# A change to a kernel

A Trainium2 kernel in raw Bass. Each change is traced through the code before it is run; then its result is given, and at the end why.

## The inputs

From the reference program:

~~~python
D_MODEL = 1024
BATCH = 1
SEQ = 1024
DEPTH = 1
DEC_BATCH = 8
DEC_SEQ = 4
PAST_LEN = 1024
PAGE_SIZE = 128
A_HEAD_DIM = 64
A_WIDTH = D_MODEL // 2
A_HEADS = A_WIDTH // A_HEAD_DIM
A_GROUPS = 2
A_HPG = A_HEADS // A_GROUPS
A_STATE = 64
A_CONV = 4
A_CONV_DIM = A_WIDTH + 2 * A_GROUPS * A_STATE
A_CHUNK = 128
B_CH = 16
B_WIDTH = D_MODEL // 2
B_GROUPS = B_WIDTH // B_CH
B_STATE = 64
C_HEAD_DIM = 64
C_WIDTH = D_MODEL // 2
C_HEADS = C_WIDTH // C_HEAD_DIM
C_KV_HEADS = 2
C_GQA = C_HEADS // C_KV_HEADS
C_KV_WIDTH = C_KV_HEADS * C_HEAD_DIM
WINDOW = 128
REL_BUCKETS = 32
REL_MAX_DIST = 128
D_FF = -(-8 * D_MODEL // (3 * 256)) * 256
N_BRANCH = 3
EPS = 1e-6
OFF_Z = 0
OFF_XBC = OFF_Z + A_WIDTH
OFF_DT = OFF_XBC + A_CONV_DIM
OFF_U = OFF_DT + A_HEADS
OFF_Q = OFF_U + B_WIDTH
OFF_K = OFF_Q + C_WIDTH
OFF_V = OFF_K + C_KV_WIDTH
OFF_GATE = OFF_V + C_KV_WIDTH
IN_COLS = OFF_GATE + N_BRANCH * D_MODEL
kernel_name = 'hybrid_ssd_s5_swa_step'
~~~

The reference program's inputs, by name, type and shape:

~~~text
x_prompt: float32 [1, 1024, 1024]
x_sample: float32 [8, 4, 1024]
state_ssd: float32 [1, 8, 8, 64, 64]
state_conv: float32 [1, 8, 3, 768]
state_s5_re: float32 [1, 8, 32, 64]
state_s5_im: float32 [1, 8, 32, 64]
cache_k: float32 [1, 8, 128, 2, 64]
cache_v: float32 [1, 8, 128, 2, 64]
norm1_w: float32 [1, 1024]
w_in: float32 [1, 1024, 5640]
conv_w: float32 [1, 4, 768]
conv_b: float32 [1, 768]
ssd_a_log: float32 [1, 8]
ssd_dt_bias: float32 [1, 8]
ssd_d: float32 [1, 8]
ssd_norm_w: float32 [1, 512]
s5_lam_re: float32 [1, 32, 64]
s5_lam_im: float32 [1, 32, 64]
s5_log_dt: float32 [1, 32]
s5_b_re: float32 [1, 32, 64, 16]
s5_b_im: float32 [1, 32, 64, 16]
s5_c_re: float32 [1, 32, 16, 64]
s5_c_im: float32 [1, 32, 16, 64]
s5_d: float32 [1, 32, 16]
s5_w_glu: float32 [1, 512, 1024]
attn_sinks: float32 [1, 8]
w_br_a: float32 [1, 512, 1024]
w_br_b: float32 [1, 512, 1024]
w_br_c: float32 [1, 512, 1024]
w_out: float32 [1, 1024, 1024]
norm2_w: float32 [1, 1024]
w_ffn_up: float32 [1, 1024, 5632]
w_ffn_down: float32 [1, 2816, 1024]
rel_bias: float32 [32, 8]
final_norm_w: float32 [1024]
~~~

## The kernel

This version passes the check below. Parts that the changes do not touch are left out, as marked.

~~~python
from contextlib import ExitStack
import math
import numpy as np
import concourse.bass as bass
from concourse import mybir
F32 = mybir.dt.float32
F32R = mybir.dt.float32r
BF16 = mybir.dt.bfloat16
ACT = mybir.ActivationFunctionType
ALU = mybir.AluOpType
AX = mybir.AxisListType
P = 128
D = 1024
SEQ = 1024
NSEQ, DSEQ = 8, 4
SMP = NSEQ * DSEQ
T = SEQ + SMP
KD = D // P
NBLK = SEQ // P
SUB = 8
CH = SEQ // SUB
CB = P // SUB
# ... lines 23 to 26 left out
CHUNKS = [(0, 384), (384, 384), (768, T - 768)]
# ... lines 28 to 34 left out
UNIT0, TILE0, TILE_END = {}, {}, []
_u = _m = 0
for _name, _n, _per in STAGES:
    UNIT0[_name], TILE0[_name] = _u, _m
# ... lines 39 to 55 left out
PCOL = {}
def _fields():
    at = 0
# ... lines 59 to 67 left out
def shape_constants():
# ... lines 69 to 71 left out
    ts, bs = js // NSEQ, js % NSEQ
# ... lines 73 to 84 left out
    half, ck = np.arange(2)[None, :, None, None], np.arange(CB)[None, None, None, :]
# ... lines 86 to 96 left out
def build(nc, io):
# ... lines 98 to 102 left out
    ps_all = top.enter_context(nc.psum_tensor("ps", [P, 8, 512], F32))
    acc = [ps_all[:, n, :] for n in range(3)]
    bank = [ps_all[:, n, :] for n in range(8)]
    def sb(stack, name, shape, dt=F32):
        return stack.enter_context(nc.sbuf_tensor(name, shape, dt))
    def sem(name):
        return top.enter_context(nc.semaphore(name))
    HH = sb(top, "HH", [P, KD, T], F32R)
    HL = sb(top, "HL", [P, KD, T], F32R)
# ... lines 112 to 114 left out
    GT = sb(top, "GT", [P, T])
# ... lines 116 to 120 left out
    def prm(name, a=0, n=None):
        at, width = PCOL[name]
        return PRM[:, at + a:at + (width if n is None else a + n)]
    IDENT = prm("ident")
# ... lines 125 to 133 left out
    p0.close()
    p1 = ExitStack()
    UF = sb(p1, "UF", [P, 4, T])
    p1.close()
    p1 = ExitStack()
# ... lines 139 to 149 left out
    PWA = sb(p1, "PWA", [P, 2, NP, 9])
    PWD = sb(p1, "PWD", [P, 2, NP, 8])
    HST = sb(p1, "HST", [P, 2, 4, YC])
    S0 = sb(p1, "S0", [P, 2, NP, NSEQ])
# ... lines 154 to 160 stand in the diff
    p1.close()
    p1 = ExitStack()
    RT = sb(p1, "RT", [P, 4, 4, CH])
    KI = sb(p1, "KI", [P, 2, 4, CH])
    KSC = sb(p1, "KSC", [P, 2, 4, CH])
    p1.close()
    p2 = ExitStack()
    PU = sb(p2, "PU", [P, 8, T])
    PX = sb(p2, "PX", [P, 12, T])
# ... lines 170 to 175 stand in the diff
    SCV = sb(pc, "SCV", [P, 6, 3, NSEQ])
# ... lines 177 to 183 stand in the diff
    BT = sb(pd, "BT", [P, P])
    ET = sb(pd, "ET", [P, 4, P])
    L = sb(pd, "L", [P, 8, P])
    CD = sb(pd, "CD", [P, 4, P])
    XD = sb(pd, "XD", [P, 512])
# ... lines 189 to 198 stand in the diff
    pz.close()
    pdt.close()
    pt = ExitStack()
    BIAS = sb(pt, "BIAS", [P, 8, 2 * P])
    BIASS = sb(pt, "BIASS", [P, 2, P + DSEQ])
    SB = sb(pt, "SB", [P, 2, 4, 2 * P])
    PT = sb(pt, "PT", [P, 2, 512])
# ... lines 206 to 219 stand in the diff
    GF = sb(p2, "GF", [P, 4, T])
    GGH = sb(p2, "GGH", [P, 4, T], F32R)
    GGL = sb(p2, "GGL", [P, 4, T], F32R)
    GLT = sb(p2, "GLT", [P, 3, 384])
    p2.close()
    p5 = ExitStack()
# ... lines 226 to 230 left out
    SQ5 = sb(p5, "SQ5", [P, T])
    AC5 = sb(p5, "AC5", [P, T])
    RS5 = sb(p5, "RS5", [P, T])
    HF5 = sb(p5, "HF5", [P, 2, 384])
# ... lines 235 to 241 stand in the diff
    N_OUT_TOTAL = 11 + KD
    LF = L[0:SMP, :, :].rearrange("p a b -> p (a b)")
    LS = LF[:, 0:512].rearrange("p (i h q) -> p i h q", i=2, h=8)
    BTM = LF[:, 512:1024].rearrange("p (b d) -> p b d", b=4)
# ... lines 246 to 248 left out
    def conv_finish(dve, stt, i):
        dve.wait_ge(th_ok, i + 1)
        stt(PX[:, i, :], TH[:, i % 2, :], 1.0, CV[:, i % 2, :], ALU.add, ALU.mult).then_inc(xbc_ok, 1)
    def softplus_and_cumsum(dve, do, sync, tt, ts, stt):
        f = lambda i: DTT[:, i, :, :]
# ... lines 254 to 260 left out
        do(ts(f(1), f(0), -1.0, ALU.mult))
# ... lines 262 to 264 left out
        dve.sem_inc(dt_m, 1)
# ... lines 266 to 289 left out
    consts_ok, split_ok = sem("consts_ok"), sem("weights_split")
    acc_done = [sem(f"acc_done{n}") for n in range(3)]
    acc_free = [sem(f"acc_free{n}") for n in range(3)]
# ... lines 293 to 305 left out
    s_gst = dma_sem("gate_stored")
# ... lines 307 to 315 left out
    mm_ok, cd_ok, xd_ok, h_ok = sem("m_ready"), sem("cd_ready"), sem("xd_ready"), sem("state_ready")
    yd_mm, ss_mm, ye_ok = sem("ssd_y_done"), sem("ssd_state_sum"), sem("ssd_y_evicted")
    s_h0, btm_ok = dma_sem("ssd_state_in"), sem("b_by_sequence")
    zt_ok, ya_ok = sem("z_tanh"), sem("y_a_ready")
    s_bias, vt_mm, vt_ok = dma_sem("bias_loaded"), sem("v_transposed"), sem("v_rows_ready")
    at_s, sb_rd, sm_ok, ex_ok, p_ok = (sem("scores_done"), sem("scores_read"), sem("max_ready"), sem("exp_done"),
                                       sem("probs_ready"))
    tp_mm, pt_ok, pv_mm, yc_ok = sem("probs_transposed"), sem("pt_ready"), sem("pv_done"), sem("y_c_ready")
    s_ks, ks_ok, s_vc, vn_mm, vn_ok = (dma_sem("k_cache"), sem("k_all_ready"), dma_sem("v_cache"),
                                       sem("v_new_transposed"), sem("v_new_ready"))
    yh_hi, yh_lo = sem("y_high"), sem("y_low")
    s_gt = [dma_sem(f"gate_loaded{i}") for i in range(2)]
    mix_ok, mx_hi, mx_lo, s_x1 = sem("mix_added"), sem("mix_high"), sem("mix_low"), dma_sem("x_again")
# ... lines 329 to 336 left out
    def blk(a, n):
        return a[:, P * n:P * n + P]
    def as_steps(a, n0, nb):
        return a[:, 0:SEQ].rearrange("p (s n c) -> p n s c", s=SUB, c=CB)[:, n0:n0 + nb]
    def as_blocks(a, nb):
        return a[:, 0:nb * P].rearrange("p (n s c) -> p n s c", s=SUB, c=CB)
    def bc(a, shape):
        return a.broadcast_to(shape)
# ... lines 345 to 351 stand in the diff
                eng.wait_ge(acc_free[n], TILE0[stage] + k + 1)
        return wait
    NORMS = [
        dict(tiles=KD, width=D, src=lambda k: X0[:, k, :], source_ready=x_wait, sq=[SQ[:, 0, :], SQ[:, 1, :]], acc=ACC, root=RS, hf=HF,
             weight="norm1"),
        dict(tiles=4, width=512, src=lambda k: PX[:, k, :], source_ready=ssd_wait, sq=[ZQ, ZR], acc=ZA, root=ZR,
             hf=None, weight="ssd_norm"),
        dict(tiles=KD, width=D, src=lambda k: X1[:, k, :], source_ready=x1_wait("out"), sq=[SQ5, GT], acc=AC5, root=RS5, hf=HF5,
             weight="norm2"),
        dict(tiles=KD, width=D, src=lambda k: X1[:, k, :], source_ready=x1_wait("down3"), sq=[SQ5, GT], acc=AC5, root=RS5, hf=None,
# ... lines 362 to 365 left out
    def norm_sum_act(q):
# ... lines 367 to 373 left out
        for n, (c0, w) in enumerate(CHUNKS):
            nc.scalar.wait_ge(ns_done, 3 * q + n + 1)
            nc.scalar.activation(m["root"][:, c0:c0 + w], bank[3 + n][:, 0:w], ACT.Sqrt, bias=prm("eps"),
                                 scale=1.0 / m["width"]).then_inc(rs_sq, 1)
# ... lines 378 to 383 left out
                dve.tensor_copy(m["acc"][:], m["sq"][0][:]).then_inc(sq_used, 1)
            else:
                dve.wait_ge(sq_used, g)
                dve.tensor_tensor(m["acc"][:], m["acc"][:], m["sq"][k % 2][:], ALU.add).then_inc(sq_used, 1)
        for n, (c0, w) in enumerate(CHUNKS):
# ... lines 389 to 393 left out
        for n, (c0, w) in enumerate(CHUNKS):
            nc.tensor.matmul(bank[3 + n][:, 0:w], prm("ones"), m["acc"][:, c0:c0 + w], start=True,
                             stop=True).then_inc(ns_done, 1)
    def norm_split_dve(q):
        m, dve, b = NORMS[q], nc.vector, HF_BASE[q]
        steps = [(n, k) for n in range(3) for k in range(KD)]
        def low(i):
            n, k = steps[i]
            c0, w = CHUNKS[n]
            dve.wait_ge(h_hi, b + i + 1)
            dve.tensor_tensor(HL[:, k, c0:c0 + w], m["hf"][:, i % 2, 0:w], HH[:, k, c0:c0 + w].bitcast(F32),
                              ALU.subtract).then_inc(h_lo, 1)
        for i, (n, k) in enumerate(steps):
            c0, w = CHUNKS[n]
# ... lines 408 to 410 left out
            dve.scalar_tensor_tensor(m["hf"][:, i % 2, 0:w], m["src"](k)[:, c0:c0 + w], prm(m["weight"], k, 1),
                                     m["root"][:, c0:c0 + w], ALU.mult, ALU.mult).then_inc(hf_done, 1)
# ... lines 413 to 415 left out
    def norm_split_act(q):
        m, b = NORMS[q], HF_BASE[q]
        for i, (n, k) in enumerate([(n, k) for n in range(3) for k in range(KD)]):
            c0, w = CHUNKS[n]
            nc.scalar.wait_ge(hf_done, b + i + 1)
# ... lines 421 to 426 stand in the diff
        sp.dma_start(PRM[:], io["params"]).then_inc(s_par, 16)
        for k in range(KD):
            sp.dma_start(X0[:, k, :], io["x"][k]).then_inc(s_x[k], 16)
        for u in range(2):
            sp.dma_start(WRAW[:, u, :], io["w"][u]).then_inc(s_raw[u], 16)
        sp.dma_start(HOT[:], io["hot"]).then_inc(s_hot, 16)
        sp.dma_start(RTAB[:], io["rtab"]).then_inc(s_hot, 16)
        def weights(i, u, slot):
            sp.wait_ge(split_ok, u - 1)
            sp.dma_start(WRAW[:, slot, :], io["w"][bass.ds(u, 1)].rearrange("a p n -> (a p) n")).then_inc(s_raw[slot], 16)
        with sp.Fori(1, UNITS // 2) as i:
            for slot in range(2):
                weights(i, i * 2 + slot, slot)
        sp.wait_ge(split_ok, UNITS - 2)
        sp.dma_start(WRAW[:, 0, :], io["w"][UNITS - 1]).then_inc(s_raw[0], 16)
        sp.wait_ge(s_out, 16 * N_OUT_TOTAL)
    @block.gpsimd
    def _(pool):
        nc.gpsimd.memset(ZERO[:], 0.0).then_inc(consts_ok, 1)
        pool.wait_ge(s_par, 16)
        nc.gpsimd.tensor_copy(IDB[:], IDENT).then_inc(consts_ok, 1)
# ... lines 448 to 450 left out
        def split(slot, loaded, lows_before, tiles_done):
            pool.wait_ge(s_raw[slot], loaded)
            if tiles_done is not None:
                pool.wait_ge(acc_done[2], tiles_done)
            nc.gpsimd.tensor_tensor(WH[:, slot, :], WRAW[:, slot, :], bc(ZERO[:, 0:1], [P, 1024]),
                                    ALU.add).then_inc(w_hi, 1)
            pool.wait_ge(w_hi, lows_before + 1)
            nc.gpsimd.tensor_tensor(WL[:, slot, :], WRAW[:, slot, :], WH[:, slot, :].bitcast(F32),
                                    ALU.subtract).then_inc(split_ok, 1)
# ... lines 460 to 478 left out
    def _(pe):
        def mm3(out, k, slot, rh, rl, start, stop):
            wh, wl = WH[:, slot, k * P:(k + 1) * P], WL[:, slot, k * P:(k + 1) * P]
# ... lines 482 to 485 left out
        def fence(inst):
            fence_set(inst)
            fence_wait()
        def fence_set(inst):
            inst.then_inc(row_tile, 1)
# ... lines 491 to 498 stand in the diff
                    pe.wait_ge(acc_free[n], no)
                for k in range(nk):
                    last = mm3(acc[n][:, 0:w], koff + k, slot, RH[:, kbase + k, c0:c0 + w], RL[:, kbase + k, c0:c0 + w],
                               k == 0, k == nk - 1)
                last.then_inc(acc_done[n], 1)
        def unit(u, slot, tiles):
            pe.wait_ge(split_ok, u + 1)
            for args, kw in tiles:
                tile(args[0], slot, *args[1:], **kw)
        def gate(g):
            u = (UNIT0["gates1"] + g) if g < 12 else (UNIT0["gates2"] + g - 12)
            no = (TILE0["gates1"] + g) if g < 12 else (TILE0["gates2"] + g - 12)
            unit(u, u % 2, [((no, 0, KD, HH, HL), {})])
        def simple_loop(name, pairs, nk, RH, RL, skip=0, kbase=0, before=None):
            u0, t0 = UNIT0[name] + skip, TILE0[name] + skip
            with pe.Fori(0, pairs) as i:
                for s in range(2):
                    unit(i * 2 + (u0 + s), (u0 + s) % 2, [((i * 2 + (t0 + s), 0, nk, RH, RL, kbase), dict(before=before))])
        pe.wait_ge(s_par, 16)
        norm_sum_pe(0)
        for j in range(4):
            unit(j, j % 2, [((j, 0, KD, HH, HL),
                             dict(before=(lambda n: pe.wait_ge(h_lo, 8 * (n + 1))) if j == 0 else None))])
        pe.wait_ge(s_hot, 32)
        for i in range(18):
            half, q = divmod(i, 9)
# ... lines 525 to 608 left out
        for i in range(4):
            u, no = UNIT0["glu"] + i, TILE0["glu"] + 2 * i
# ... lines 611 to 634 left out
        def ssd_chunk(n):
            smp = n == NBLK
            rows = SMP if smp else P
# ... lines 638 to 695 left out
            else:
                for b in range(NSEQ):
                    if b % 4 == 0:
                        pe.wait_ge(btm_ok, b // 4 + 1)
                    if b >= 2:
                        pe.wait_ge(h_ok, NBLK + b)
# ... lines 702 to 707 left out
                    last.then_inc(ss_mm, 1)
        ssd_setup()
        for n in range(NBLK + 1):
            ssd_chunk(n)
# ... lines 712 to 726 stand in the diff
                last = nc.tensor.matmul(bank[3 + i // 2][:, at + lo:at + 256], blk(PU[64 * kv:64 * kv + 64, 4 + i, :], n),
# ... lines 728 to 803 stand in the diff
        for p, nf in enumerate(FFN_PASSES):
            simple_loop(f"up{p}", nf, KD, HH, HL,
                        before=(lambda n: pe.wait_ge(h_lo, 24 + 8 * (n + 1))) if p == 0 else None)
            ff += nf
# ... lines 808 to 811 left out
    def _(act):
        outs = [0]
        def out_dma(dst, src):
            act.dma_start(dst, src).then_inc(s_out, 16)
            outs[0] += 1
        def outs_landed():
            act.wait_ge(s_out, 16 * outs[0])
        def evict(no, dst):
            for n, (c0, w) in enumerate(CHUNKS):
                act.wait_ge(acc_done[n], no + 1)
                nc.scalar.copy(dst[:, c0:c0 + w], acc[n][:, 0:w]).then_inc(acc_free[n], 1)
        def evicted(no):
            for n in range(3):
                act.wait_ge(acc_free[n], no + 1)
        def gate(g):
            no = (TILE0["gates1"] + g) if g < 12 else (TILE0["gates2"] + g - 12)
            if g >= 1:
                act.wait_ge(s_gst, 16 * g)
            for n, (c0, w) in enumerate(CHUNKS):
                act.wait_ge(acc_done[n], no + 1)
                nc.scalar.activation(GT[:, c0:c0 + w], acc[n][:, 0:w], ACT.Tanh, scale=0.5).then_inc(acc_free[n], 1)
            evicted(no)
            act.dma_start(tscr[g], GT[:]).then_inc(s_gst, 16)
# ... lines 835 to 847 left out
        for i in range(18):
            half, q = divmod(i, 9)
# ... lines 850 to 921 left out
        for i in range(4):
            no = TILE0["glu"] + 2 * i
# ... lines 924 to 931 left out
        for i, dst in enumerate(dests):
# ... lines 933 to 950 left out
        act.dma_start(H0[:], io["h0"]).then_inc(s_h0, 16)
        for n in range(NBLK + 1):
            smp = n == NBLK
            rows = SMP if smp else P
# ... lines 955 to 957 left out
            nc.scalar.copy(BT[0:rows, :], bank[4][0:rows, 0:P]).then_inc(bt_ok, 1)
            act.wait_ge(e_mm, 2 * n + 2)
            if n >= 1:
                act.wait_ge(h_ok, n + 1)
                act.wait_ge(cd_ok, n)
            etf = ET[:].rearrange("p a b -> p (a b)")
            for g in range(2):
                nc.scalar.activation(etf[64 * g:64 * g + 64, 0:4 * rows], bank[5 + g][64 * g:64 * g + 64, 0:4 * rows],
                                     ACT.Exp).then_inc(et_half, 1)
            act.wait_ge(et_half, 2 * n + 2)
            act.sem_inc(et_ok, 1)
            act.wait_ge(m_mm, n + 1)
            if n >= 1:
                act.wait_ge(yd_mm, n)
                act.wait_ge(xd_ok, n)
            for h in range(8):
                dst = LS[:, 0, h, :] if smp else L[:, h, :]
# ... lines 975 to 992 stand in the diff
                act.dma_start(BIAS[s * CB:(s + 1) * CB, :, half * P:half * P + P],
                              bass.AP(tensor=bscr.tensor, offset=(SUB - 1 - s + half * (2 * SUB - 1)) * CB,
                                      ap=[[(2 * SUB - 1) * 2 * CB, CB], [BW, 8], [1, P]])).then_inc(s_bias, 16)
        for r in range(0, P, 16):
            act.dma_start(BIASS[r:r + 16, :, :],
# ... lines 998 to 1058 stand in the diff
                nc.scalar.copy(HH[:, (4, 0, 4)[q] + j, :], src).then_inc(yh_hi, 1)
        def load_gate(t):
            q, j = divmod(t, 8)
# ... lines 1062 to 1078 stand in the diff
            for k in range(KD):
                nc.scalar.copy(HH[:, k, c0:c0 + w], y_dst(k)[:, c0:c0 + w]).then_inc(mx_hi, 1)
        act.wait_ge(mx_lo, 24)
        for k in range(KD):
            act.dma_start(X1[:, k, :], io["x"][k]).then_inc(s_x[k], 16)
# ... lines 1084 to 1086 left out
        for p, nf in enumerate(FFN_PASSES):
            t0 = TILE0[f"up{p}"]
            for f in range(nf):
                no = t0 + 2 * f
                for n, (c0, w) in enumerate(CHUNKS):
                    act.wait_ge(acc_done[n], no + 1)
                    nc.scalar.activation(FS[:, n, 0:w], acc[n][:, 0:w], ACT.Silu).then_inc(acc_free[n], 1)
                if f == 0 and p > 0:
                    act.wait_ge(acc_done[2], t0)
                for n, (c0, w) in enumerate(CHUNKS):
                    act.wait_ge(acc_free[n], no + 2)
                    nc.scalar.copy(FH[:, f, c0:c0 + w], FM[:, n, 0:w]).then_inc(f_hi, 1)
# ... lines 1099 to 1105 left out
    def _(dve):
        count = [0]
        def do(ins):
            ins.then_inc(chain, 1)
            count[0] += 1
        def sync():
            dve.wait_ge(chain, count[0])
        def tt(out, a, b, op=ALU.mult):
            return nc.vector.tensor_tensor(out, a, b, op)
        def ts(out, a, s1, op0, s2=None, op1=None):
            if op1 is None:
                return nc.vector.tensor_scalar(out, a, s1, None, op0)
            return nc.vector.tensor_scalar(out, a, s1, s2, op0, op1)
        def stt(out, a, s, b, op0=ALU.mult, op1=ALU.mult):
            return nc.vector.scalar_tensor_tensor(out=out, in0=a, scalar=s, in1=b, op0=op0, op1=op1)
# ... lines 1121 to 1165 left out
        def unit(re, im):
            do(tt(t4[0], re, re))
            do(tt(t4[1], im, im))
            sync()
            do(tt(t4[0], t4[0], t4[1], ALU.add))
            sync()
            do(ts(t4[0], t4[0], -0.5, ALU.mult, 1.5, ALU.add))
            sync()
            do(tt(re, re, t4[0]))
            do(tt(im, im, t4[0]))
            sync()
# ... lines 1177 to 1320 left out
        for i in range(4):
            no = TILE0["glu"] + 2 * i
# ... lines 1323 to 1374 left out
        for n in range(NBLK + 1):
            smp = n == NBLK
            rows = SMP if smp else P
# ... lines 1378 to 1402 left out
            tt(XD[0:rows].rearrange("p (h d) -> p h d", d=HD), XS[0:rows].rearrange("p (h d) -> p h d", d=HD),
               bc(DE[0:rows, :].unsqueeze(2), [rows, 8, HD])).then_inc(xd_ok, 1)
            for g in range(2):
                cbt = bank[4][0:rows, P + 128 * g:P + 128 * g + rows]
                if smp:
                    last = tt(LS[:, 1, 4 * g:4 * g + 4, :], LS[:, 0, 4 * g:4 * g + 4, :],
                              bc(cbt.unsqueeze(1), [rows, 4, rows]))
# ... lines 1410 to 1413 left out
            dve.sem_inc(mm_ok, 1)
            if not smp:
# ... lines 1416 to 1419 left out
                tt(hn, hn, bank[3][:, 0:256].rearrange("p (k d) -> p k d", d=HD), ALU.add).then_inc(h_ok, 1)
            dve.wait_ge(yd_mm, n + 1)
            for i in range(4):
                xi = PX[:, i, SEQ:T] if smp else blk(PX[:, i, :], n)
# ... lines 1424 to 1429 stand in the diff
            else:
                dve.wait_ge(bt_ok, NBLK + 1)
            tt(BTM, bc(BT[0:SMP, :].unsqueeze(1), [SMP, 4, P]),
               bc(prm("seqmask", 4 * half, 4)[0:SMP, :].unsqueeze(2), [SMP, 4, P])).then_inc(btm_ok, 1)
            for b in range(4 * half, 4 * half + 4):
                etf = ET[:].rearrange("p a b -> p (a b)")[:, 0:4 * SMP].rearrange("p (k q) -> p k q", k=4)
                do(tt(H0[:, b, :, :], H0[:, b, :, :], bc(etf[:, :, SMP - NSEQ + b:SMP - NSEQ + b + 1], [P, 4, HD])))
                sync()
# ... lines 1438 to 1449 stand in the diff
            stt(PX[:, k, :], PX[:, k, :], prm("ssd_norm", k, 1), ZR[:], ALU.mult, ALU.mult).then_inc(yn_ok, 1)
        dve.wait_ge(s_ks, 16)
        nc.vector.tensor_copy(KS[:, :, P:P + DSEQ],
                              PX[:, 6, SEQ:T].rearrange("p (t b) -> p b t", b=NSEQ)).then_inc(ks_ok, 1)
        for d in range(2):
            for i in range(4):
                last = nc.vector.tensor_copy(QS[:, :, 16 * d + 4 * i:16 * d + 4 * i + 4],
# ... lines 1457 to 1478 stand in the diff
                else:
                    last = stt(z[:, 2 * j:2 * j + 2, :], ps, HD ** -0.5, BIAS[:, 4 * kv + 2 * j:4 * kv + 2 * j + 2, :],
                               ALU.mult, ALU.add)
                do(last)
# ... lines 1483 to 1489 stand in the diff
            sync()
            do(ts(m[:, 1, :], m[:, 0, :], -1.0, ALU.mult))
# ... lines 1492 to 1544 stand in the diff
                i += 1
                dve.wait_ge(mx_hi, i)
                tt(HL[:, k, c0:c0 + w], y_dst(k)[:, c0:c0 + w], HH[:, k, c0:c0 + w].bitcast(F32),
                   ALU.subtract).then_inc(mx_lo, 1)
        def add_to_x1(stage):
            for k in range(KD):
                no = TILE0[stage] + k
                if stage == "out":
                    dve.wait_ge(s_x[k], 32)
                for n, (c0, w) in enumerate(CHUNKS):
                    dve.wait_ge(acc_done[n], no + 1)
                    tt(X1[:, k, c0:c0 + w], X1[:, k, c0:c0 + w], acc[n][:, 0:w], ALU.add).then_inc(acc_free[n], 1)
# ... lines 1557 to 1560 left out
        for p, nf in enumerate(FFN_PASSES):
            t0 = TILE0[f"up{p}"]
            for f in range(nf):
                no = t0 + 2 * f
                for n, (c0, w) in enumerate(CHUNKS):
                    dve.wait_ge(acc_done[n], no + 2)
                    dve.wait_ge(acc_free[n], no + 1)
                    if ff > 0:
                        dve.wait_ge(f_lo, 3 * ff - 2 + n)
                    tt(FM[:, n, 0:w], FS[:, n, 0:w], acc[n][:, 0:w]).then_inc(acc_free[n], 1)
# ... lines 1571 to 1582 left out
def kernel(**inputs):
# ... lines 1584 to 1607 left out
    branch = []
# ... lines 1609 to 1629 left out
    def put(name, v):
        at, n = PCOL[name]
        v = _np.asarray(v)
        par[0:v.shape[0], at:at + n] = v
    def rows(v):
# ... lines 1635 to 1667 left out
    vc = a["cache_v"][0].reshape(NSEQ, P, P).transpose(1, 0, 2)
# ... lines 1669 to 1674 left out
    io, arrays = {}, {}
    for name, v in ins.items():
        arrays["in_" + name] = _np.ascontiguousarray(v, dtype=f32)
        io[name] = nc.dram_tensor("in_" + name, v.shape, F32, kind="ExternalInput").ap()
    for name, shape in outs.items():
        io[name] = nc.dram_tensor("out_" + name, shape, F32, kind="ExternalOutput").ap()
# ... lines 1681 to 1699 left out
~~~

## The check

Each version is built for the chip and then run in the instruction-level simulator with its race detector on. The run must end, and the outputs must be finite and agree with the reference within bounds. A version can fail by a data race, a semaphore race, a deadlock, NaN or inf, wrong values, a read of memory that it has not written, or a refusal by the build. The simulator fills memory that was never written with NaN and refuses most reads of bytes that still belong to an earlier tile. The race detector takes semaphore waits and drains, with what follows from them, as order. Queue order serves between TensorE's matmuls and transposes, except in the row-tile case below; on another engine it does not order a compute instruction's write after an earlier compute instruction's read, whatever the distance. It also counts as data races, when nothing orders them, two engines on one PSUM bank and 32-partition quadrant, reads included; two matmuls from different row tiles of one tiling mode into one bank and quadrant; and two Pool instructions in which different Q7 cores both read or both write the same 16 partitions, the cores being counted from each operand's start partition. A wait on an engine's compute instruction covers its earlier compute instructions. Most reads of SBUF or PSUM bytes last written under another tensor's name are refused, padding included.

## Change 1, to the kernel above

~~~diff
--- before.py
+++ after.py
@@ -154,7 +154,6 @@
     FIN = sb(p1, "FIN", [P, 2, NP])
     FINS = sb(p1, "FINS", [P, 2, NP, NSEQ])
     TS4 = sb(p1, "TS4", [P, 4, NP, NSEQ])
-    s5_left = nc.sbuf_bytes_remaining
     p1.close()
     p1 = ExitStack()
     KTS = sb(p1, "KTS", [P, SUB, NG, 16])
@@ -170,6 +169,7 @@
     pc = ExitStack()
     pdt = ExitStack()
     DTT = sb(pdt, "DTT", [P, 10, 9, 8])
+    ZB = [DTT[:, 0:4].rearrange("p a b c -> p (a b c)")[:, 0:2 * P].rearrange("p (a c) -> p a c", a=2)]
     CV = sb(pc, "CV", [P, 2, T])
     TH = sb(pc, "TH", [P, 2, T])
     DTF = sb(pc, "DTF", [P, T])
@@ -177,7 +177,6 @@
     CST = sb(pc, "CST", [P, 6, 3])
     CSS = sb(pc, "CSS", [P, 6, 24])
     CW = sb(pc, "CW", [P, 30])
-    conv_left = nc.sbuf_bytes_remaining
     pc.close()
     pd = ExitStack()
     XS = sb(pd, "XS", [P, 512])
@@ -189,10 +188,9 @@
     DE = sb(pd, "DE", [P, 8])
     HS = sb(pd, "HS", [P, 2, 4, HD])
     H0 = sb(pd, "H0", [P, NSEQ, 4, HD])
-    ssd_left = nc.sbuf_bytes_remaining
+    ZB.append(sb(pd, "ZB", [P, 2, P]))
     pd.close()
     pz = ExitStack()
-    ZT = sb(pz, "ZT", [P, 2, T])
     ZQ = sb(pz, "ZQ", [P, T])
     ZA = sb(pz, "ZA", [P, T])
     ZR = sb(pz, "ZR", [P, T])
@@ -206,14 +204,11 @@
     KS = sb(pt, "KS", [P, NSEQ, P + DSEQ])
     QS = sb(pt, "QS", [P, NSEQ, 32])
     SM = sb(pt, "SM", [P, 2, 6, 4])
-    attn_left = nc.sbuf_bytes_remaining
     pt.close()
-    VN = BIAS[0:DSEQ, 0:4, :].rearrange("p a b -> p (a b)")
-    VC = BIAS[:, 4:8, :].rearrange("p a b -> p (a b)").rearrange("p (s d) -> p s d", s=NSEQ)
-    pm = ExitStack()
-    GTB = sb(pm, "GTB", [P, 2, T])
-    MT = sb(pm, "MT", [P, 2, 384])
-    pm.close()
+    GTB = PX[:, 8:10, :]
+    MT = PX[:, 10, 0:2 * 384].rearrange("p (a c) -> p a c", a=2)
+    VC = PX[:, 11, 0:NSEQ * P].rearrange("p (s d) -> p s d", s=NSEQ)
+    VN = GT[0:DSEQ, 0:NSEQ * P]
     p2.close()
     p2 = ExitStack()
     sb(p2, "padPU", [P, 8, T])
@@ -235,7 +230,7 @@
     p5.close()
     def dma_sem(name):
         return sem("dma_" + name)
-    w_hi, et_half, pt_first, vn_half = sem("w_high"), sem("exp_acum_half"), sem("pt_first_half"), sem("v_new_half")
+    w_hi, et_half, vn_half = sem("w_high"), sem("exp_acum_half"), sem("v_new_half")
     kt_ok = sem("kt_ready")
     red_pre, conv_last, yn_ok = sem("s5_angle_clamped"), sem("conv_last_tap"), sem("y_a_normed")
     bsscr = nc.dram_tensor("bias_s_scratch", (8, BW_S), F32, kind="Internal").ap()
@@ -345,7 +340,7 @@
     def x_wait(eng, k):
         eng.wait_ge(s_x[k], 16)
     def ssd_wait(eng, k):
-        eng.wait_ge(ya_ok, k + 1)
+        eng.wait_ge(ya_ok, NBLK + 1)
     def x1_wait(stage):
         def wait(eng, k):
             for n in range(3):
@@ -421,6 +416,10 @@
             nc.scalar.copy(HH[:, k, c0:c0 + w], m["hf"][:, i % 2, 0:w]).then_inc(h_hi, 1)
     def y_dst(j):
         return PX[:, j, :] if j < 4 else PU[:, j - 4, :]
+    ATTN_STEPS = [*range(NBLK), None, *range(NBLK, 2 * NBLK)]
+    NSTEP = len(ATTN_STEPS)
+    def branch_at(p):
+        return None if ATTN_STEPS[p] is None else ATTN_STEPS[p]
     block = top.enter_context(nc.Block())
     @block.sync
     def _(sp):
@@ -491,8 +490,9 @@
             fences[0] += 1
         def fence_wait():
             pe.wait_ge(row_tile, fences[0])
-        def tile(no, slot, koff, nk, RH, RL, kbase=0, before=None):
-            for n, (c0, w) in enumerate(CHUNKS):
+        def tile(no, slot, koff, nk, RH, RL, kbase=0, before=None, chunks=range(3)):
+            for n in chunks:
+                c0, w = CHUNKS[n]
                 if before is not None:
                     before(n)
                 if not (isinstance(no, int) and no == 0):
@@ -712,15 +712,42 @@
         gate(21)
         pe.wait_ge(h_ok, NBLK + 1 + NSEQ)
         norm_sum_pe(1)
+        gate(22)
+        gate(23)
         pe.wait_ge(rs_sq, 6)
-        pe.wait_ge(h_ok, NBLK + 1 + NSEQ)
+        pe.wait_ge(ye_ok, NBLK + 1)
         for n in range(NBLK):
-            last = nc.tensor.transpose(bank[5 + n // 4][:, (n % 4) * P:(n % 4 + 1) * P], blk(PX[:, 7, :], n), IDENT)
+            nc.tensor.transpose(bank[6 + n // 4][:, (n % 4) * P:(n % 4 + 1) * P], blk(PX[:, 7, :], n), IDENT)
+        for b in range(NSEQ):
+            r = 32 * (b // 4)
+            last = nc.tensor.matmul(bank[5][r:r + DSEQ, (b % 4) * P:(b % 4 + 1) * P], PX[:, 7, SEQ + b:T:NSEQ], IDENT,
+                                    start=True, stop=True)
         last.then_inc(vt_mm, 1)
-        def scores(a):
+        def branch(t, chunks):
+            q, no = t // 8, TILE0["branch"] + t
+            u = UNIT0["branch"] + t // 2
+            if t % 8 == 0 and chunks[0] == 0:
+                pe.wait_ge(yh_lo, 4 * (q + 1))
+            if t % 2 == 0 and chunks[0] == 0:
+                pe.wait_ge(split_ok, u + 1)
+            tile(no, u % 2, 4 * (t % 2), 4, HH, HL, (4, 0, 4)[q], chunks=chunks)
+        def scores(p):
+            a = ATTN_STEPS[p]
+            if p >= 1:
+                pe.wait_ge(sb_rd, p)
+            if a is None:
+                pe.wait_ge(ks_ok, 2)
+                for kv in range(2):
+                    if kv == 1:
+                        fence(last)
+                    for b in range(NSEQ):
+                        r, y = 32 * (b % 4), 2 * (b // 4) + kv
+                        o = bank[3 + y // 2][r:r + 32, (y % 2) * 256:(y % 2) * 256 + P + DSEQ]
+                        last = nc.tensor.matmul(o, QS[64 * kv:64 * kv + 64, b, :], KS[64 * kv:64 * kv + 64, b, :],
+                                                start=True, stop=True)
+                last.then_inc(at_s, 1)
+                return
             n, kv = divmod(a, 2)
-            if a >= 1:
-                pe.wait_ge(sb_rd, a)
             lo = P if n == 0 else 0
             for i in range(4):
                 at = (i % 2) * 256
@@ -728,76 +755,59 @@
                                         PX[64 * kv:64 * kv + 64, 6, P * (n - 1) + lo:P * (n + 1)],
                                         start=True, stop=True)
             last.then_inc(at_s, 1)
-        def pv(a):
-            n, kv = divmod(a, 2)
-            pe.wait_ge(p_ok, a + 1)
-            if a >= 1:
-                pe.wait_ge(pt_ok, a)
+        def transposed_probs(p):
+            a = ATTN_STEPS[p]
+            pe.wait_ge(p_ok, p + 1)
+            if p >= 1:
+                pe.wait_ge(pt_ok, p)
             else:
                 pe.wait_ge(vt_ok, 2)
-            for half in range(1 if n == 0 else 0, 2):
-                for i in range(4):
-                    last = nc.tensor.transpose(bank[5 + half][:, i * P:(i + 1) * P],
-                                               SB[:, a % 2, i, half * P:half * P + P], IDENT)
+                pe.wait_ge(vn_ok, 1)
+            if a is None:
+                for y in range(4):
+                    nc.tensor.transpose(bank[5][:, y * P:(y + 1) * P], SB[:, p % 2, y, 0:P], IDENT)
+                    last = nc.tensor.transpose(bank[6][0:DSEQ, y * P:(y + 1) * P], SB[:, p % 2, y, P:P + DSEQ], IDENT)
+            else:
+                for half in range(1 if a < 2 else 0, 2):
+                    for i in range(4):
+                        last = nc.tensor.transpose(bank[5 + half][:, i * P:(i + 1) * P],
+                                                   SB[:, p % 2, i, half * P:half * P + P], IDENT)
             last.then_inc(tp_mm, 1)
-            pe.wait_ge(pt_ok, a + 1)
-            if a >= 1:
-                pe.wait_ge(yc_ok, a)
-            else:
-                pe.wait_ge(ye_ok, NBLK + 1)
+        def pv(p):
+            a = ATTN_STEPS[p]
+            pe.wait_ge(pt_ok, p + 1)
+            if p >= 1:
+                pe.wait_ge(yc_ok, p)
+            if a is None:
+                pe.wait_ge(s_vc, 16)
+                for b in range(NSEQ):
+                    for kv in range(2):
+                        at = (2 * (b // 4) + kv) * P + 32 * (b % 4)
+                        o = bank[7][64 * kv:64 * kv + 64, b * 16:(b + 1) * 16]
+                        nc.tensor.matmul(o, VC[:, b, 64 * kv:64 * kv + 64], PT[:, 0, at:at + 16], start=True, stop=False)
+                        last = nc.tensor.matmul(o, VN[:, b * P + 64 * kv:b * P + 64 * kv + 64], PT[0:DSEQ, 1, at:at + 16],
+                                                start=False, stop=True)
+                last.then_inc(pv_mm, 1)
+                return
+            n, kv = divmod(a, 2)
             vt = PX[:, 7, 0:SEQ].rearrange("p (n d) -> p n d", n=NBLK)
             o = bank[7][64 * kv:64 * kv + 64, :]
             if n >= 1:
                 nc.tensor.matmul(o, vt[:, n - 1, 64 * kv:64 * kv + 64], PT[:, 0, :], start=True, stop=False)
             nc.tensor.matmul(o, vt[:, n, 64 * kv:64 * kv + 64], PT[:, 1, :], start=(n == 0), stop=True).then_inc(pv_mm, 1)
         scores(0)
-        for a in range(2 * NBLK):
-            if a in (4, 8):
-                gate({4: 22, 8: 23}[a])
-            if a + 1 < 2 * NBLK:
-                scores(a + 1)
-            pv(a)
-        pe.wait_ge(ks_ok, 2)
-        pe.wait_ge(sb_rd, 2 * NBLK)
-        for kv in range(2):
-            if kv == 1:
-                fence(last)
-            for b in range(NSEQ):
-                r, y = 32 * (b % 4), 2 * (b // 4) + kv
-                o = bank[3 + y // 2][r:r + 32, (y % 2) * 256:(y % 2) * 256 + P + DSEQ]
-                last = nc.tensor.matmul(o, QS[64 * kv:64 * kv + 64, b, :], KS[64 * kv:64 * kv + 64, b, :],
-                                        start=True, stop=True)
-        last.then_inc(at_s, 1)
-        pe.wait_ge(pt_ok, 2 * NBLK)
-        for b in range(NSEQ):
-            last = nc.tensor.transpose(bank[5 + b // 4][0:DSEQ, (b % 4) * P:(b % 4 + 1) * P],
-                                       PX[:, 7, SEQ + b:T:NSEQ], IDENT)
-        last.then_inc(vn_mm, 1)
-        pe.wait_ge(vn_ok, 1)
-        pe.wait_ge(p_ok, 2 * NBLK + 1)
-        for y in range(4):
-            nc.tensor.transpose(bank[5][:, y * P:(y + 1) * P], SB[:, 0, y, 0:P], IDENT)
-            last = nc.tensor.transpose(bank[6][0:DSEQ, y * P:(y + 1) * P], SB[:, 0, y, P:P + DSEQ], IDENT)
-        last.then_inc(tp_mm, 1)
-        pe.wait_ge(pt_ok, 2 * NBLK + 1)
-        pe.wait_ge(s_vc, 16)
-        pe.wait_ge(yc_ok, 2 * NBLK)
-        for b in range(NSEQ):
-            for kv in range(2):
-                y = 2 * (b // 4) + kv
-                at = y * P + 32 * (b % 4)
-                o = bank[7][64 * kv:64 * kv + 64, b * 16:(b + 1) * 16]
-                nc.tensor.matmul(o, VC[:, b, 64 * kv:64 * kv + 64], PT[:, 0, at:at + 16], start=True, stop=False)
-                last = nc.tensor.matmul(o, VN[:, b * P + 64 * kv:b * P + 64 * kv + 64], PT[0:DSEQ, 1, at:at + 16],
-                                        start=False, stop=True)
-        last.then_inc(pv_mm, 1)
-        for q in range(3):
-            for i in range(4):
-                u, no = UNIT0["branch"] + 4 * q + i, TILE0["branch"] + 8 * q + 2 * i
-                if i == 0:
-                    pe.wait_ge(yh_lo, 4 * (q + 1))
-                kb = (4, 0, 4)[q]
-                unit(u, u % 2, [((no, 0, 4, HH, HL, kb), {}), ((no + 1, 4, 4, HH, HL, kb), {})])
+        for p in range(NSTEP):
+            if p + 1 < NSTEP:
+                scores(p + 1)
+            t = branch_at(p)
+            if t is not None:
+                branch(t, [0, 1])
+            transposed_probs(p)
+            if t is not None:
+                branch(t, [2])
+            pv(p)
+        for t in range(16, 24):
+            branch(t, [0, 1, 2])
         simple_loop("out", 4, KD, HH, HL, before=lambda n: pe.wait_ge(mx_lo, 8 * (n + 1)))
         norm_sum_pe(2)
         ff = 0
@@ -975,18 +985,19 @@
                 last = nc.scalar.activation(dst, bank[5 + h // 4][0:rows, (h % 4) * rows:(h % 4 + 1) * rows], ACT.Exp,
                                             bias=DTT[0:rows, 7, n, h:h + 1])
             last.then_inc(l_ok, 1)
+            if n >= 1:
+                act.wait_ge(ya_ok, n)
+            z = PX[:, 8:12, SEQ:T] if smp else PX[:, 8:12, P * n:P * n + P]
+            for half in range(2):
+                last = nc.scalar.activation(ZB[half][:, :, 0:rows], z[:, 2 * half:2 * half + 2, :], ACT.Tanh, scale=0.5)
+            last.then_inc(zt_ok, 1)
             gate(12 + n)
         act.wait_ge(h_ok, NBLK + 1 + NSEQ)
         out_dma(io["ssd_p"], HS[:, 0, :, :])
         out_dma(io["ssd_s"], H0[:])
-        outs_landed()
-        act.wait_ge(ye_ok, NBLK + 1)
-        for k in range(4):
-            if k >= 2:
-                act.wait_ge(ya_ok, k - 1)
-            nc.scalar.activation(ZT[:, k % 2, :], PX[:, 8 + k, :], ACT.Tanh, scale=0.5).then_inc(zt_ok, 1)
         gate(21)
         norm_sum_act(1)
+        outs_landed()
         act.wait_ge(yn_ok, 4)
         for s in range(SUB):
             for half in range(2):
@@ -998,61 +1009,12 @@
                           bass.AP(tensor=bsscr.tensor, offset=0,
                                   ap=[[P + DSEQ, 16], [4 * BW_S, 2], [1, P + DSEQ]])).then_inc(s_bias, 16)
         act.dma_start(KS[:, :, 0:P], io["ks"]).then_inc(s_ks, 16)
+        act.dma_start(VC[:], io["vc"]).then_inc(s_vc, 16)
+        gate(22)
+        gate(23)
         act.wait_ge(vt_mm, 1)
         for i in range(2):
-            nc.scalar.copy(PX[:, 7, 512 * i:512 * i + 512], bank[5 + i][:]).then_inc(vt_ok, 1)
-        def exps(a):
-            smp = a == 2 * NBLK
-            act.wait_ge(sm_ok, a + 1)
-            w = P + DSEQ if smp else 2 * P
-            for i in range(4):
-                v = SB[:, a % 2, i, 0:w]
-                nc.scalar.activation(v, v, ACT.Exp, bias=SM[:, a % 2, 1, i:i + 1], accum_out=SM[:, a % 2, 3, i:i + 1])
-            nc.scalar.activation(SM[:, a % 2, 4, :], SM[:, a % 2, 2, :], ACT.Exp).then_inc(ex_ok, 1)
-        def p_rows(a):
-            n = a // 2
-            act.wait_ge(tp_mm, a + 1)
-            if a >= 1:
-                act.wait_ge(pv_mm, a)
-            if n >= 1:
-                nc.scalar.copy(PT[:, 0, :], bank[5][:]).then_inc(pt_first, 1)
-            nc.scalar.copy(PT[:, 1, :], bank[6][:]).then_inc(pt_ok, 1)
-            act.wait_ge(pv_mm, a + 1)
-            kv = a % 2
-            for i in range(4):
-                last = nc.scalar.copy(blk(PU[64 * kv:64 * kv + 64, 4 + i, :], n),
-                                      bank[7][64 * kv:64 * kv + 64, i * P:(i + 1) * P])
-            last.then_inc(yc_ok, 1)
-        exps(0)
-        for a in range(2 * NBLK):
-            if a in (4, 8):
-                gate({4: 22, 8: 23}[a])
-            if a + 1 < 2 * NBLK:
-                exps(a + 1)
-            p_rows(a)
-        act.wait_ge(sb_rd, 2 * NBLK)
-        act.dma_start(VC[:], io["vc"]).then_inc(s_vc, 16)
-        act.wait_ge(vn_mm, 1)
-        for i in range(2):
-            nc.scalar.copy(VN[:, 512 * i:512 * i + 512], bank[5 + i][0:DSEQ, :]).then_inc(vn_half, 1)
-        act.wait_ge(vn_half, 2)
-        act.sem_inc(vn_ok, 1)
-        act.wait_ge(ks_ok, 1)
-        out_dma(io["kns"], KS[:, :, DSEQ:P + DSEQ])
-        out_dma(io["vns"][P - DSEQ:P], VN.rearrange("p (s d) -> p s d", s=NSEQ))
-        act.wait_ge(s_vc, 16)
-        out_dma(io["vns"][0:P - DSEQ], VC[DSEQ:P, :, :])
-        exps(2 * NBLK)
-        act.wait_ge(tp_mm, 2 * NBLK + 1)
-        nc.scalar.copy(PT[:, 0, :], bank[5][:]).then_inc(pt_first, 1)
-        nc.scalar.copy(PT[0:DSEQ, 1, :], bank[6][0:DSEQ, :]).then_inc(pt_first, 1)
-        act.wait_ge(pt_first, 2 * NBLK)
-        act.sem_inc(pt_ok, 1)
-        act.wait_ge(pv_mm, 2 * NBLK + 1)
-        for i in range(4):
-            last = nc.scalar.copy(PU[:, 4 + i, SEQ:T].rearrange("p (t b) -> p t b", b=NSEQ),
-                                  bank[7][:, 0:P].rearrange("p (b i t) -> p i t b", i=4, t=DSEQ)[:, i])
-        last.then_inc(yc_ok, 1)
+            nc.scalar.copy(PX[:, 7, 512 * i:512 * i + 512], bank[6 + i][:]).then_inc(vt_ok, 1)
         def y_high(q):
             for j in range(4):
                 src = [PU[:, j, :], PX[:, j, :], PU[:, 4 + j, :]][q]
@@ -1062,17 +1024,60 @@
             if t >= 2:
                 act.wait_ge(acc_free[2], TILE0["branch"] + t - 1)
             act.dma_start(GTB[:, t % 2, :], tscr[(8, 0, 16)[q] + j]).then_inc(s_gt[t % 2], 16)
+        def exps(p):
+            act.wait_ge(sm_ok, p + 1)
+            w = P + DSEQ if ATTN_STEPS[p] is None else 2 * P
+            for i in range(4):
+                v = SB[:, p % 2, i, 0:w]
+                nc.scalar.activation(v, v, ACT.Exp, bias=SM[:, p % 2, 1, i:i + 1], accum_out=SM[:, p % 2, 3, i:i + 1])
+            nc.scalar.activation(SM[:, p % 2, 4, :], SM[:, p % 2, 2, :], ACT.Exp).then_inc(ex_ok, 1)
+        def p_rows(p):
+            a = ATTN_STEPS[p]
+            act.wait_ge(tp_mm, p + 1)
+            if p >= 1:
+                act.wait_ge(pv_mm, p)
+            k = DSEQ if a is None else P
+            if a is None or a >= 2:
+                nc.scalar.copy(PT[:, 0, :], bank[5][:])
+            nc.scalar.copy(PT[0:k, 1, :], bank[6][0:k, :]).then_inc(pt_ok, 1)
+            act.wait_ge(pv_mm, p + 1)
+            if a is None:
+                for i in range(4):
+                    last = nc.scalar.copy(PU[:, 4 + i, SEQ:T].rearrange("p (t b) -> p t b", b=NSEQ),
+                                          bank[7][:, 0:P].rearrange("p (b i t) -> p i t b", i=4, t=DSEQ)[:, i])
+            else:
+                n, kv = divmod(a, 2)
+                for i in range(4):
+                    last = nc.scalar.copy(blk(PU[64 * kv:64 * kv + 64, 4 + i, :], n),
+                                          bank[7][64 * kv:64 * kv + 64, i * P:(i + 1) * P])
+            last.then_inc(yc_ok, 1)
         act.wait_ge(acc_done[2], TILE_END[UNIT0["branch"] - 1])
         y_high(0)
+        act.wait_ge(s_gst, 24 * 16)
+        for i in range(2):
+            nc.scalar.copy(VN[:, 512 * i:512 * i + 512], bank[5][32 * i:32 * i + DSEQ, :]).then_inc(vn_half, 1)
+        act.wait_ge(vn_half, 2)
+        act.sem_inc(vn_ok, 1)
+        load_gate(0)
+        load_gate(1)
+        exps(0)
         y_high(1)
-        act.wait_ge(yc_ok, 2 * NBLK + 1)
+        act.wait_ge(ks_ok, 1)
+        out_dma(io["kns"], KS[:, :, DSEQ:P + DSEQ])
+        out_dma(io["vns"][P - DSEQ:P], VN.rearrange("p (s d) -> p s d", s=NSEQ))
+        act.wait_ge(s_vc, 16)
+        out_dma(io["vns"][0:P - DSEQ], VC[DSEQ:P, :, :])
+        for p in range(NSTEP):
+            if p + 1 < NSTEP:
+                exps(p + 1)
+            t = branch_at(p)
+            if t is not None and 1 <= t < 15:
+                load_gate(t + 1)
+            p_rows(p)
+        y_high(2)
+        for t in range(16, 24):
+            load_gate(t)
         outs_landed()
-        act.wait_ge(s_gst, 24 * 16)
-        for t in range(24):
-            load_gate(t)
-            if t == 9:
-                act.wait_ge(acc_done[2], TILE0["branch"] + 8)
-                y_high(2)
         act.wait_ge(acc_done[2], TILE0["out"])
         act.wait_ge(mix_ok, 72)
         for n, (c0, w) in enumerate(CHUNKS):
@@ -1424,6 +1429,17 @@
                 yi = bank[7][:, i * P:i * P + rows]
                 last = stt(xi, xi, prm("ssd_d", i, 1), yi, ALU.mult, ALU.add)
             last.then_inc(ye_ok, 1)
+            dve.wait_ge(zt_ok, n + 1)
+            c0, c1 = (SEQ, T) if smp else (P * n, P * n + P)
+            for half in range(2):
+                zb = ZB[half][:, :, 0:rows]
+                do(stt(zb, zb, 1.0, PX[:, 8 + 2 * half:10 + 2 * half, c0:c1], ALU.add, ALU.mult))
+            sync()
+            dve.wait_ge(ye_ok, n + 1)
+            for half in range(2):
+                y = PX[:, 2 * half:2 * half + 2, c0:c1]
+                last = stt(y, y, 0.5, ZB[half][:, :, 0:rows], ALU.mult, ALU.mult)
+            last.then_inc(ya_ok, 1)
         for half in range(2):
             if half == 1:
                 dve.wait_ge(ss_mm, NBLK + 4)
@@ -1438,12 +1454,6 @@
                 dve.wait_ge(ss_mm, NBLK + b + 1)
                 tt(H0[:, b, :, :], H0[:, b, :, :], bank[(3, 4)[b % 2]][:, 0:256].rearrange("p (k d) -> p k d", d=HD),
                    ALU.add).then_inc(h_ok, 1)
-        for k in range(4):
-            zt = ZT[:, k % 2, :]
-            dve.wait_ge(zt_ok, k + 1)
-            do(stt(zt, zt, 1.0, PX[:, 8 + k, :], ALU.add, ALU.mult))
-            sync()
-            stt(PX[:, k, :], PX[:, k, :], 0.5, zt, ALU.mult, ALU.mult).then_inc(ya_ok, 1)
         norm_sum_dve(1)
         dve.wait_ge(rs_ok, 6)
         for k in range(4):
@@ -1457,22 +1467,23 @@
                                              PU[:, 4 + i, SEQ:T].rearrange("p (t b) -> p b t", b=NSEQ))
         last.then_inc(ks_ok, 1)
         dve.wait_ge(s_bias, 24 * 16)
-        def maxima(a):
-            smp = a == 2 * NBLK
-            n, kv = divmod(a, 2)
-            z = SB[:, a % 2, :, :]
+        def maxima(p):
+            a = ATTN_STEPS[p]
+            smp, first = a is None, a is not None and a < 2
+            z = SB[:, p % 2, :, :]
             w = P + DSEQ if smp else 2 * P
-            if a >= 2:
-                dve.wait_ge(tp_mm, a - 1)
-            if n == 0:
+            if p >= 2:
+                dve.wait_ge(tp_mm, p - 1)
+            if first:
                 do(nc.vector.memset(z, NEG))
                 sync()
-            dve.wait_ge(at_s, a + 1)
+            dve.wait_ge(at_s, p + 1)
+            kv = 0 if smp else a % 2
             for j in range(2):
                 ps = bank[3 + j].rearrange("p (i w) -> p i w", i=2)
                 if smp:
                     last = stt(z[:, 2 * j:2 * j + 2, 0:w], ps[:, :, 0:w], HD ** -0.5, BIASS[:], ALU.mult, ALU.add)
-                elif n == 0:
+                elif first:
                     v = lambda x: x[:, :, P:]
                     last = stt(v(z[:, 2 * j:2 * j + 2, :]), v(ps), HD ** -0.5, v(BIAS[:, 4 * kv + 2 * j:4 * kv + 2 * j + 2, :]),
                                ALU.mult, ALU.add)
@@ -1483,7 +1494,7 @@
             sync()
             dve.sem_inc(sb_rd, 1)
             sink = prm("sinks_s") if smp else prm("sinks", 4 * kv, 4)
-            m = SM[:, a % 2, :, :]
+            m = SM[:, p % 2, :, :]
             do(nc.vector.tensor_reduce(m[:, 0, :], z[:, :, 0:w], AX.X, ALU.max))
             sync()
             do(tt(m[:, 0, :], m[:, 0, :], sink, ALU.max))
@@ -1492,53 +1503,54 @@
             do(tt(m[:, 2, :], sink, m[:, 0, :], ALU.subtract))
             sync()
             dve.sem_inc(sm_ok, 1)
-        def probs(a):
-            m = SM[:, a % 2, :, :]
-            w = P + DSEQ if a == 2 * NBLK else 2 * P
-            dve.wait_ge(ex_ok, a + 1)
+        def probs(p):
+            m = SM[:, p % 2, :, :]
+            w = P + DSEQ if ATTN_STEPS[p] is None else 2 * P
+            dve.wait_ge(ex_ok, p + 1)
             do(tt(m[:, 5, :], m[:, 3, :], m[:, 4, :], ALU.add))
             sync()
             do(nc.vector.reciprocal(m[:, 5, :], m[:, 5, :]))
             sync()
-            z = SB[:, a % 2, :, 0:w]
+            z = SB[:, p % 2, :, 0:w]
             tt(z, z, bc(m[:, 5, :].unsqueeze(2), [P, 4, w])).then_inc(p_ok, 1)
-        maxima(0)
-        for a in range(2 * NBLK):
-            if a + 1 <= 2 * NBLK - 1:
-                maxima(a + 1)
-            probs(a)
-        maxima(2 * NBLK)
-        probs(2 * NBLK)
         def y_low(q):
             for j in range(4):
                 src = [PU[:, j, :], PX[:, j, :], PU[:, 4 + j, :]][q]
                 k = (4, 0, 4)[q] + j
                 dve.wait_ge(yh_hi, 4 * q + j + 1)
                 tt(HL[:, k, :], src, HH[:, k, :].bitcast(F32), ALU.subtract).then_inc(yh_lo, 1)
+        mt = [0]
+        def mix(t):
+            q, j = divmod(t, 8)
+            no = TILE0["branch"] + t
+            dve.wait_ge(s_gt[t % 2], 16 * (t // 2 + 1))
+            for n, (c0, w) in enumerate(CHUNKS):
+                dve.wait_ge(acc_done[n], no + 1)
+                if mt[0] >= 2:
+                    dve.wait_ge(mix_ok, mt[0] - 1)
+                half = MT[:, mt[0] % 2, 0:w]
+                stt(half, GTB[:, t % 2, c0:c0 + w], 1.0, acc[n][:, 0:w], ALU.add, ALU.mult).then_inc(acc_free[n], 1)
+                dve.wait_ge(acc_free[n], no + 1)
+                dst = y_dst(j)[:, c0:c0 + w]
+                if q == 0:
+                    ts(dst, half, 0.5, ALU.mult).then_inc(mix_ok, 1)
+                else:
+                    dve.wait_ge(mix_ok, mt[0])
+                    stt(dst, half, 0.5, dst, ALU.mult, ALU.add).then_inc(mix_ok, 1)
+                mt[0] += 1
+        maxima(0)
         y_low(0)
         y_low(1)
-        mt = [0]
-        for q in range(3):
-            for j in range(8):
-                t = 8 * q + j
-                no = TILE0["branch"] + t
-                if t == 10:
-                    y_low(2)
-                dve.wait_ge(s_gt[t % 2], 16 * (t // 2 + 1))
-                for n, (c0, w) in enumerate(CHUNKS):
-                    dve.wait_ge(acc_done[n], no + 1)
-                    if mt[0] >= 2:
-                        dve.wait_ge(mix_ok, mt[0] - 1)
-                    tmp2 = MT[:, mt[0] % 2, 0:w]
-                    stt(tmp2, GTB[:, t % 2, c0:c0 + w], 1.0, acc[n][:, 0:w], ALU.add, ALU.mult).then_inc(acc_free[n], 1)
-                    dve.wait_ge(acc_free[n], no + 1)
-                    dst = y_dst(j)[:, c0:c0 + w]
-                    if q == 0:
-                        ts(dst, tmp2, 0.5, ALU.mult).then_inc(mix_ok, 1)
-                    else:
-                        dve.wait_ge(mix_ok, mt[0])
-                        stt(dst, tmp2, 0.5, dst, ALU.mult, ALU.add).then_inc(mix_ok, 1)
-                    mt[0] += 1
+        dve.wait_ge(yh_lo, 8)
+        for p in range(NSTEP):
+            probs(p)
+            if p + 1 < NSTEP:
+                maxima(p + 1)
+            if branch_at(p) is not None:
+                mix(branch_at(p))
+        y_low(2)
+        for t in range(16, 24):
+            mix(t)
         i = 0
         for n, (c0, w) in enumerate(CHUNKS):
             for k in range(KD):
~~~

### Trace

1. Hunks in order.
   - `s5_left`, `conv_left`, `ssd_left` and `attn_left` go.
   - `ZB[0]` is a view of DTT fields 0-3. `ZB[1]` is a new [P,2,P] tensor in `pd`. `ZT` goes, so ZQ, ZA and ZR move down.
   - GTB, MT and VC become views of PX 8:12, and VN a view of GT rows 0:4. `pt_first` goes.
   - `ssd_wait` waits `ya_ok` 9. `ATTN_STEPS`, `NSTEP` and `branch_at` are added. `tile` gains `chunks`.
   - PE: gates 22 and 23 move up, new-V goes to bank 5, V blocks to banks 6 and 7, and the sample step becomes p=8 with branch tiles interleaved.
   - ACT: tanh per chunk, `outs_landed` after the norm, gate loads spread out.
   - DVE: z gating per chunk, `mix(t)` inside the attention loop.

2. Layout, in floats from the end of DTT (720). `pd`: XS 0-512, BT 512-640, ET 640-1152, L 1152-2176, CD 2176-2688, XD 2688-3200, DE 3200-3208, HS 3208-3720, H0 3720-5768, ZB 5768-6024. `pt` starts at DTT: 2048+264+2048+1024+1056+256+48 = 6744 = 720+6024. The enlarged `pd` ends where `pt` already ended, so nothing grows past a known fit.

3. Does moving `outs_landed()` behind `norm_sum_act(1)` let the norm overwrite HS or H0 while the output DMAs read them? ZQ is 0-1056, ZA 1056-2112, ZR 2112-3168. HS begins at 3208, so the norm stays below both DMA sources. The writes that do hit HS and H0 come later. SB (1592-3640) is written after `s_bias` 24*16, PT (3640-4664) by ACT copies after `outs_landed()`, KS (4664-5720) is loaded by a DMA after `outs_landed()`, and QS is written after `s_ks`. ACT itself issues those DMAs behind `outs_landed()`.

4. Do the norm buffers meet readers of ET, L or XD? `act.wait_ge(h_ok, NBLK + 1 + NSEQ)` precedes them. The last `h_ok` follows `ss_mm` and `yd_mm`, so the PE reads and DVE uses are behind it.

5. ZB reuse. Chunk 0: ACT writes both halves and `zt_ok` becomes 1. DVE waits 1, makes (tanh+1)*z, then `sync()`, waits `ye_ok` 1, multiplies y by 0.5 and ZB, and `ya_ok` becomes 1. Chunk 1: ACT waits `ya_ok` 1 before rewriting. Chunk 8: it waits 8, rows 32, columns SEQ:T. The final count is 9, which `ssd_wait` asks for. Both DVE multiplies precede the increment. The formula equals the removed one.

6. Does the `ya_ok` wait close a cycle? ACT in chunk n needs DVE's end of chunk n-1, which needs `zt_ok` n (already given) and `yd_mm` n. ACT already waited `yd_mm` n a few lines above and had finished gate(12+n-1). No cycle appears.

7. ZB[0] takes 256 of the 288 floats of DTT fields 0-3. Printed uses are `f(0)` and `f(1)` in softplus, and field 7 as the exp bias. Whether fields 2 or 3 are read in later chunks lies in lines left out; no printed line reads them there. The order of ACT's z evictions before the first tanh is also partly left out; the printed wait before it is `m_mm`.

8. Banks at the V transposes. Bank 5 was the third norm bank; `rs_sq` 6 covers ACT's Sqrt reads. Bank 7 is covered by `ye_ok` 9, bank 6 by the same chain through `l_ok`. New-V matmuls write `bank[5][r:r + DSEQ]`, r = 0 or 32, with K=128, so there is only one row tile and the start partitions are legal quadrants. Each is start and stop, so clearing the bits spoils no sum, as the Trainium skill's PSUM page explains. `vt_mm` on the last covers all. ACT then overwrites PX[:,7,0:SEQ], leaving SEQ:T alone. The first transposes wait `vt_ok` 2 and `vn_ok` 1, so banks 5, 6 and 7 are free.

9. Who writes VN, VC and GTB before they are read? VN: ACT waits `s_gst` 24*16, so the gate-23 store has left GT, then copies b=0..3 from partitions 0-3 and b=4..7 from 32-35. VC: DMA after `yn_ok` 4, hence after all z reads; PE waits `s_vc`. GTB loads come after `s_gst`. MT is written first by DVE. Bytes and names agree.

10. Counts, p=0: PE scores(1) waits `sb_rd` 1, branch(0) waits `yh_lo` 4, transposes wait `p_ok` 1. DVE runs maxima(0), y_low(0), y_low(1), probs(0), maxima(1), mix(0). ACT gives exps(0) before y_high(1), then exps(1), which needs maxima(1), which needs scores(1), issued already. No cycle. mix(0) needs chunk 2, issued after the transposes, whose probs are earlier on DVE.

11. p=8 (None): scores(8) wait `sb_rd` 8, so the row-tile change from p=7 is ordered. The change between kv 0 and 1 has `fence(last)`. The slot is 8%2=0, and transposes read exactly columns 0:132. PV waits `pt_ok` 9 on the second PT copy, and the first is earlier on ACT. `yc_ok` 8 protects bank 7. Then p=9 is a=8, and the slots follow p everywhere. p=16 is a=15.

12. Gate loads: 0 and 1 first, t=1..14 load 2..15, then 16..23. load_gate(t+1) needs `acc_free[2]` of tile t-1, given by mix(t-1) in an earlier step. `s_gt` waits 16*(t//2+1) match two slots, with one load in flight per semaphore.

13. Does early mixing destroy sources? Mix writes PX 0:4 and PU 0:4. y_a and y_b were copied before `dve.wait_ge(yh_lo, 8)`. Q sits in PU 4:8, K in PX 6, V in PX 7. y_c overwrites only a block already scored; the next scores use other rows or columns.

14. The removed wait `acc_done[2]` TILE0+8 before y_high(2): ACT has passed `pv_mm` 17, which follows branch(15) on PE, whose matmuls complete in program order. HH 4..7 are therefore no longer read. DVE's y_low(2) follows mix(15).

15. PE gate(23) needs ACT's gate(22), which stands after `yn_ok`; on PE that chain needs norm_sum_pe(1) and gate(22), both issued before it. `TILE_END` covers gate 23 before y_high(0). Dropping `pt_first` loses nothing, since `pt_ok` sits on the later copy.

16. No fault follows from the printed lines. The riskiest new access is the norm writing under live HS/H0 stores, closed by ZR ending at 3168 against HS at 3208. What remains open is the unseen use of DTT fields 2-3. The forecast is a pass.

Verdict before the run: it passes the check (chance of passing: 77 in 100).

### Result

The version failed with a data race.

~~~text
RaceCondition: Single-core race (core 0)
READ(PU) without proper synchronization with prior op WRITE(PU) which is Activation instruction #694, but this READ is only synchronized with Activation instructions through #693.
Prior Instruction I-8020 : ACT TensorCopy wait:S[pv_done]>=17 out=[dt.float32@PU_set+545792:[[8448, 64], [1, 128]]] in=[dt.float32@ps_set+265728:[[4096, 64], [1, 128]]] 
Current Instruction I-8024 : ACT TensorCopy out=[dt.float32r@HH_set+4224:[[8448, 128], [1, 1056]]] in=[dt.float32@PU_set+4224:[[8448, 128], [1, 1056]]]  update:S[y_high]++1
~~~

## Trying a fix

The prior instruction, I-8020, is an ACT copy that waits `pv_done` 17 and writes PU at 545792 = 64*8448 + 4*1056 + 896: in `p_rows(16)`, a=15, the i=0 copy of block 7, kv=1. The current one, I-8024, is the first copy of `y_high(2)`: it reads all of `PU[:, 4, :]`, from 4224, into HH. ACT is known done only through #693, while the write is #694. Both stand on ACT with no wait between them, and queue order does not make the write visible. The change deleted `act.wait_ge(yc_ok, 2 * NBLK + 1)`, which had supplied it. `pv_mm` 17 orders PE only. The repair must wait for the last of the four copies: `yc_ok` 17, NSTEP, directly before `y_high(2)`. `y_high(0)` and `y_high(1)` read no `p_rows` output.

~~~diff
--- before.py
+++ after.py
@@ -1075,4 +1075,5 @@
                 load_gate(t + 1)
             p_rows(p)
+        act.wait_ge(yc_ok, NSTEP)
         y_high(2)
         for t in range(16, 24):
~~~

Each of the 17 `p_rows` calls raises `yc_ok` once, on its last copy, so the wait at 17 covers every write to PU 4:8, the sample columns included. All increments precede it on ACT and need nothing later, so no cycle or space is added. What could still fail lies after this point: tiles 16 to 23, their gate loads, or buffers moved by the change; their printed counts agree. Chance of passing: 88 in 100.

The patched version passed the check.

The run confirms the cause: one wait on `yc_ok` at 17 closes the race, nothing later failed, and the patched version was not run on a chip. It cures the fault. "`pv_mm` 17 orders PE only" is false: PE's `pv(16)` waits `pt_ok` 17, so it also orders ACT's earlier PT copies.

## Why change 1 failed

The check takes semaphore waits and drains as order, and lets queue order serve between TensorE's matmuls and transposes, except between two matmuls from different row tiles of one tiling mode into one bank and quadrant; the message shows that queue position does not order an ACT write before a later ACT read.

Chip harm is unclear. The Trainium skill's VectorE page reports stale same-engine reads, one with a ScalarE accumulator, between consecutive instructions, and that one intervening DVE op removes them. Here three ScalarE copies stand between each of the last four writes and its read.

The trace in hindsight. Step 14 stopped short at "The removed wait `acc_done[2]` TILE0+8 before y_high(2)". It tested only HH's old readers, PE order and the place of `y_low(2)`, never what `y_high(2)` reads. The same hunk also deletes the wait on `yc_ok`. Step 1 did not list that wait and no later step visited it.

Step 13 followed y_c only as overwriting Q, not to its next reader. Step 10 traced `yc_ok` nowhere, and step 11 saw it only as PE's guard of bank 7. Step 16's "No fault follows from the printed lines" is therefore false.

DTT fields 2-3, left open in step 7, drew no complaint: the patched version keeps that layout.

To carry over. When a change deletes a wait, even one on an engine's own semaphore, find every later access that the wait ordered, and check that a remaining wait or drain, or queue order between TensorE's matmuls and transposes (which does not serve two matmuls from different row tiles of one tiling mode into one bank and quadrant), still orders it after the accesses that the wait covered. Here a list of every removed `wait_ge` on ACT would have shown it.
